# A change to a kernel

A Trainium2 kernel in raw Bass. Each change is traced through the code before it is run; then its result is given, and at the end why.

## The inputs

From the reference program:

~~~python
D_MODEL = 1024
BATCH = 1
SEQ = 1024
DEPTH = 2
DEC_BATCH = 1
DEC_SEQ = 32
PAST_LEN = 1024
CHUNK = 64
N_META = 16
Q_BLOCK = 128
GROUP_W = D_MODEL // 4
D_MIX = 4 * GROUP_W
H_A = 4
DK_A = GROUP_W // H_A
DV_A = GROUP_W // H_A
H_B = 4
HD_B = GROUP_W // H_B
FOX_BIAS_MEAN = 2.0
H_C = 4
HD_C = GROUP_W // H_C
H_IDX = 8
D_IDX = 32
TOP_K_MAX = 256
IDX_SCALE = (H_IDX * D_IDX) ** -0.5
H_D = 4
HD_D = GROUP_W // H_D
ROPE_BASE = 10000.0
EPS = 1e-6
SPLIT_SIZES = (
    GROUP_W, GROUP_W, GROUP_W, GROUP_W,
    GROUP_W, GROUP_W, GROUP_W, H_B, GROUP_W,
    GROUP_W, HD_C, HD_C, GROUP_W, H_IDX * D_IDX, D_IDX, H_IDX,
    GROUP_W, GROUP_W, GROUP_W, GROUP_W,
)
N_IN = sum(SPLIT_SIZES)
kernel_name = 'hymba_hgrn2_fox_dsa_retnet_stream'
_drawn_inputs = setup_inputs
def setup_inputs(seed: int = 0) -> dict:
    key = jax.random.key(seed)
    ks = jax.random.split(key, 17)
    nrm = lambda k, s, scale=1.0: jax.random.normal(k, s, jnp.float32) * scale
    return {
        'x_prompt': nrm(ks[0], (BATCH, SEQ, D_MODEL)),
        'x_sample': nrm(ks[1], (DEC_BATCH, DEC_SEQ, D_MODEL)),
        'state_hgrn': nrm(ks[2], (DEPTH, DEC_BATCH, H_A, DK_A, DV_A), 0.5),
        'cache_fox_k': nrm(ks[3], (DEPTH, DEC_BATCH, PAST_LEN, H_B, HD_B)),
        'cache_fox_v': nrm(ks[4], (DEPTH, DEC_BATCH, PAST_LEN, H_B, HD_B)),
        'cache_fox_logf': jax.nn.log_sigmoid(FOX_BIAS_MEAN + nrm(ks[5], (DEPTH, DEC_BATCH, PAST_LEN, H_B))),
        'cache_dsa_k': nrm(ks[6], (DEPTH, DEC_BATCH, PAST_LEN, HD_C)),
        'cache_dsa_v': nrm(ks[7], (DEPTH, DEC_BATCH, PAST_LEN, HD_C)),
        'cache_dsa_idx_k': nrm(ks[8], (DEPTH, DEC_BATCH, PAST_LEN, D_IDX)),
        'state_ret': nrm(ks[9], (DEPTH, DEC_BATCH, H_D, HD_D, HD_D), 0.5),
        'meta_tokens': nrm(ks[10], (N_META, D_MODEL)),
        'w_in': nrm(ks[11], (DEPTH, D_MODEL, N_IN), D_MODEL ** -0.5),
        'w_out': nrm(ks[12], (DEPTH, D_MIX, D_MODEL), D_MIX ** -0.5),
        'fox_bias': FOX_BIAS_MEAN + nrm(ks[13], (DEPTH, H_B), 0.5),
        'hgrn_lb': nrm(ks[14], (DEPTH, H_A * DK_A), 0.5),
        'norm_pre': 1.0 + nrm(ks[15], (DEPTH, D_MODEL), 0.05),
        'norm_post': 1.0 + nrm(ks[16], (DEPTH, D_MODEL), 0.05),
    }
def setup_inputs(seed=0):
    import zlib
    import numpy as np
    out = dict(_drawn_inputs(seed))
    spreads = {}
    factors = {}
    for name, (base, spread) in spreads.items():
        noise = np.random.default_rng([zlib.crc32(name.encode()), seed]).standard_normal(out[name].shape)
        drawn = base * np.exp(spread * noise) if base else spread * noise
        out[name] = __import__('jax').numpy.asarray(drawn.astype(out[name].dtype))
    for name, factor in factors.items():
        out[name] = (out[name] * factor).astype(out[name].dtype)
    return out
~~~

## The kernel

This version passes the check below. Parts that the changes do not touch are left out, as marked.

~~~python
from contextlib import ExitStack
import numpy as np
import concourse.bass as bass
from concourse import mybir
F32, BF16, U8, I32 = mybir.dt.float32, mybir.dt.bfloat16, mybir.dt.uint8, mybir.dt.int32
ALU = mybir.AluOpType
ACT = mybir.ActivationFunctionType
X = mybir.AxisListType.X
P = 128
D, DEPTH, SEQ, NS, META, PAST = 1024, 2, 1024, 32, 16, 1024
H, HD = 4, 64
NI, DI = 8, 32
# ... lines 13 to 15 left out
NT = 1 + SEQ // P
CH = D // P
HALF = 64
SMETA = HALF - META
NCACHE = PAST // P
N_IN = 4012
AQ, AF, AI, AG, BQ, BK, BV, BF, BG = 0, 256, 512, 768, 1024, 1280, 1536, 1792, 1796
CQ, CK, CV, CG, CIQ, CIK, CIW, DQ, DK, DV, DG = 2052, 2308, 2372, 2436, 2692, 2948, 2980, 2988, 3244, 3500, 3756
GROUPS = [(CIQ, DQ)] + [(c, min(c + 512, CIQ)) for c in range(BQ, CIQ, 512)] + [(c, c + 512) for c in (*range(0, BQ, 512), *range(DQ, N_IN, 512))]
NG = len(GROUPS)
# ... lines 26 to 30 left out
def constants():
# ... lines 32 to 52 left out
    rows = np.zeros((P, NT))
# ... lines 54 to 74 left out
    c0 = np.arange(HALF)
# ... lines 76 to 88 left out
    def pack(parts, dtype):
        at, where, cols = 0, {}, []
# ... lines 91 to 104 left out
def encoder(nc, ins, outs, cf_d, cb_d, cm_d, cf_at, cb_at, cm_at):
    (x_prompt, x_sample, state_hgrn, cache_fox_k, cache_fox_v, cache_fox_logf, cache_dsa_k, cache_dsa_v,
     cache_dsa_idx_k, state_ret, meta_tokens, w_in, w_out, fox_bias, hgrn_lb, norm_pre, norm_post) = ins
# ... lines 108 to 110 left out
    prj_d = nc.dram_tensor("projected", (NT * P, N_IN), F32, kind="Internal").ap()
    res_t = res_d.rearrange("(t p) n -> t p n", p=P)
    prj_t = prj_d.rearrange("(t p) n -> p t n", p=P)
    ctx = ExitStack()
    with ctx:
        def sb(name, shape, dt=F32):
            return ctx.enter_context(nc.sbuf_tensor(name, shape, dt))
        all_sems = []
        def sem(name):
# ... lines 120 to 125 stand in the diff
        def C(name):
            return cf[:, slice(*cf_at[name])]
        def CB(name):
            return cb[:, slice(*cb_at[name])]
        wring = sb("wring", [P, 2 * CH * 512])
        xnT_arena = sb("xnT_arena", [P, CH * NT * P])
# ... lines 132 to 142 left out
        ARENA = 21900
        arena = sb("arena", [P, ARENA])
        xnT = xnT_arena[:, :].rearrange("p (c n) -> p c n", c=CH)
        def carve(base, size):
            at = [0]
# ... lines 148 to 158 left out
        cut = carve(arena, ARENA)
        WMAX = width(NT - 1)
        UNITS = ["s"] + list(range(2, NT))
        uw = {"s": SW, **{t: width(t) for t in range(2, NT)}}
        score = {u: cut([uw[u]]) for u in UNITS}
# ... lines 164 to 174 left out
        idxc = cut([NCACHE, DI])
        ca = carve(xnT_arena, CH * NT * P)
        foxKT = ca([H, WMAX])
        foxV = ca([NT, H * HD])
        ptile = [ca([NT * P]) for _ in range(2)]
        pbuf = relu
        cn = carve(arena[:, sum(uw.values()) + 2 * WMAX:], ARENA - sum(uw.values()) - 2 * WMAX)
        dsaKT = cn([WMAX])
# ... lines 183 to 189 stand in the diff
        lf_all = cn([NT, H])
        lf_t1 = cn([NT, H])
        lf_t2 = cn([NT, H])
        lfc = cn([NCACHE, H])
        negc = cn([NCACHE + 1 + NT, H])
        run_c = cn([NCACHE + 1, H])
        run_p = cn([NT, H])
# ... lines 197 to 238 left out
        ps = ctx.enter_context(nc.psum_tensor("ps", [P, 8 * 512], F32))
# ... lines 240 to 242 left out
        jobs = [(g, t) for g in range(NG) for t in T_all]
        IJ = [(u, h) for u in UNITS for h in range(NI)]
        tile_of = lambda u: 0 if u == "s" else u
        AU = [(m, u) for m in ("fox", "dsa") for u in ["s"] + T_all]
        AJ = [(m, u, h) for m, u in AU for h in ([0] if u == "s" else range(H))]
        KS = {(m, u): ([(m, u, j) for j in range(NCACHE + 1)] if u == "s" else [(m, u, 0)]) for m, u in AU}
        KSL = [k for mu in AU for k in KS[mu]]
        FKS = [k for k in KSL if k[0] == "fox"]
# ... lines 251 to 253 left out
        ld_w = [sem(f"ld_w{i}") for i in range(2)]
        ld_w_slot, ld_w_at = ring(list(range(NG)) + ["out"], len(ld_w))
# ... lines 256 to 260 left out
        p_mm, p_mm_at = sem("p_mm"), steps(jobs)
        p_ev, p_ev_at = sem("p_ev"), steps(jobs)
        st_out = [sem(f"st_out{i}") for i in range(4)]
        st_out_slot, st_out_at = ring([j for j in jobs if j[0] > 0], len(st_out))
        IT = [("c", 0), ("c", 1), ("k", 0), ("k", 1), ("k", 2)] + [("q", u) for u in UNITS]
# ... lines 266 to 270 left out
        i_relu, i_relu_at = sem("i_relu"), steps(IJ)
        i_acc, i_acc_at = sem("i_acc"), steps(IJ)
        pen_done, pen_done_at = sem("pen_done"), steps(UNITS)
        lf_min, lf_ln, lf_ready, lf_sums, lf_negc = (sem(n) for n in ("lf_min", "lf_ln", "lf_ready", "lf_sums", "lf_negc"))
# ... lines 275 to 281 stand in the diff
        lb_diff, lb_exp = sem("lb_diff"), sem("lb_exp")
        ld_q = [sem(f"ld_q{i}") for i in range(2)]
        ld_q_slot, ld_q_at = ring(AU, len(ld_q))
        ka_ready, ka_ready_at = sem("ka_ready"), steps(["ones"] + FKS)
        def pieces_of(mu):
            m, u = mu
            if u == "s":
                return [(PAST, NS, 512 - NS)] + [(j * P, P, 512 + j * P) for j in range(NCACHE)]
            return [(0, HALF, 512 - HALF)] + [(HALF + P * j, P, 512 + P * j) for j in range(u)]
        def span(mu):
            cols = [(c, w) for _, w, c in pieces_of(mu)]
            return min(c for c, _ in cols), max(c + n for c, n in cols)
        def pt_groups(mu):
            ch = pieces_of(mu)
# ... lines 296 to 315 stand in the diff
        a_teA, a_teA_at = sem("a_teA"), steps([a for a in AT if evac_of[a] == "A"])
        a_teD, a_teD_at = sem("a_teD"), steps([a for a in AT if evac_of[a] == "D"])
        a_sc, a_sc_at = sem("a_sc"), steps(AJ)
        a_max, a_max_at = sem("a_max"), steps(AJ)
# ... lines 320 to 328 stand in the diff
        ld_res = [sem(f"ld_res{i}") for i in range(3)]
        ld_res_slot, ld_res_at = ring(T_all, len(ld_res))
        LEV = [(t, j) for t in T_all for j in (["ret", 0] + list(range(1, 6 if t == 0 else 8)))]
        EXPS = [k for k in LEV if k[1] not in ("ret", 0)]
        def pair(k):
            return 2 - 2 * ([j for t, j in LEV if t == k[0]].index(k[1]) % 2)
# ... lines 335 to 378 left out
        with nc.Block() as block:
            @block.sync
            def _(sp):
# ... lines 382 to 385 left out
                sp.dma_start(res_d[0:NS], x_sample[0]).then_inc(ld_init, 16)
# ... lines 387 to 389 left out
                sp.dma_start(res_d[NS:SMETA], arena[0:SMETA - NS, 0:D]).then_inc(ld_init, 16)
# ... lines 391 to 394 left out
            def _(dve):
# ... lines 396 to 402 left out
        with nc.Fori(0, DEPTH) as layer:
            at_layer = bass.ds(layer, 1)
            with nc.Block() as block:
                @block.sync
                def _(sp):
                    def per_layer(src, n):
                        return src[at_layer].broadcast_to([P, n])
                    def w_group(g):
                        a, b = GROUPS[g]
                        dst = wring[:, CH * 512 * (g % 2):CH * 512 * (g % 2) + CH * (b - a)].rearrange("p (c n) -> p c n", c=CH)
                        sp.dma_start(dst, w_in[at_layer, :, a:b].rearrange("o (c p) n -> p (o c) n", p=P)).then_inc(ld_w[ld_w_slot[g]], 16)
# ... lines 414 to 422 left out
                    sp.dma_start(idxc, cache_dsa_idx_k[at_layer, 0].rearrange("o (j p) d -> p (o j) d", p=P)).then_inc(ld_layer, 16)
# ... lines 424 to 427 left out
                    for g in range(2, G_ATT + 2):
                        sp.wait_ge(p_mm, p_mm_at[(g - 2, NT - 1)])
# ... lines 430 to 438 left out
                    sp.dma_start(lfc, cache_fox_logf[at_layer, 0].rearrange("o (j p) h -> p (o j) h", p=P)).then_inc(ld_fox, 16)
                    sp.dma_start(dsaKV, prj_t[:, :, CK:CK + 2 * HD]).then_inc(ld_dsa, 16)
                    sp.dma_start(dsaKc, cache_dsa_k[at_layer, 0].rearrange("o (j p) d -> p (o j) d", p=P)).then_inc(ld_dsa, 16)
                    sp.dma_start(dsaVc, cache_dsa_v[at_layer, 0].rearrange("o (j p) d -> p (o j) d", p=P)).then_inc(ld_dsa, 16)
# ... lines 443 to 472 stand in the diff
                            sp.wait_ge(a_tr, a_tr_at[("q",) + AU[n - 2]])
# ... lines 474 to 482 stand in the diff
                        shape = "o t h d -> (o t) (h d)" if n == 256 else "o t d -> (o t) d"
                        op, os_ = out_p[at_layer, 0].rearrange(shape), out_s[at_layer, 0].rearrange(shape)
                        sp.dma_start(op[0:META], prj_d[SMETA:HALF, col:col + n]).then_inc(st_misc, 16)
                        sp.dma_start(op[META:], prj_d[P:, col:col + n]).then_inc(st_misc, 16)
                        sp.dma_start(os_, prj_d[0:NS, col:col + n]).then_inc(st_misc, 16)
                        misc += 48
                    for s in range(4):
                        keys = [j for j in jobs if j[0] > 0 and st_out_slot[j] == s]
                        sp.wait_ge(st_out[s], st_out_at[keys[-1]])
                    sp.wait_ge(attend_end["A"], 1)
                    sp.wait_ge(attend_end["D"], 1)
                    sp.wait_ge(attend_end["P"], 1)
                    for s, src in ((s_hgrn, state_hgrn), (s_ret, state_ret)):
                        for e in range(2):
                            sp.dma_start(s[e * HD:(e + 1) * HD, 0, :, :],
                                         src[at_layer, 0].rearrange("o (g e) k v -> e k (o g) v", e=2)[e]).then_inc(st_init, 16)
                    def mix_loads(t):
# ... lines 500 to 503 left out
                        sp.dma_start(LA[t % 3], prj_d[r, 0:768].rearrange("p (a n) -> p a n", a=3)).then_inc(ld_mix[ld_mix_slot[t]], 16)
                        sp.dma_start(LD[t % 3], prj_d[r, DQ:DQ + 768].rearrange("p (a n) -> p a n", a=3)).then_inc(ld_mix[ld_mix_slot[t]], 16)
                        for i, col in enumerate((AG, BG, CG, DG)):
                            sp.dma_start(LG[t % 3][:, i, :], prj_d[r, col:col + 256]).then_inc(ld_mix[ld_mix_slot[t]], 16)
# ... lines 508 to 539 left out
                def _(pe):
                    mm, tr = nc.tensor.matmul, nc.tensor.transpose
# ... lines 542 to 551 left out
                    def project(g, t, free):
                        a, b = GROUPS[g]
                        k = jobs.index((g, t))
                        if t == 0:
                            pe.wait_ge(ld_w[ld_w_slot[g]], ld_w_at[g])
# ... lines 557 to 562 left out
                        o.then_inc(p_mm, 1)
# ... lines 564 to 567 left out
                    def index_turn(n):
                        what, i = IT[n]
# ... lines 570 to 574 left out
                                o = tr(bank(b, P * g, P), idxtok[:, tile_of(i), g * P:(g + 1) * P], C("ident"))
# ... lines 576 to 582 left out
                    for n, (u, h) in enumerate(IJ):
# ... lines 584 to 589 left out
                        rows = NS if u == "s" else P
# ... lines 591 to 597 left out
                    def forget_sums():
# ... lines 599 to 606 left out
                        mm(sums(NCACHE, 1, NS), C("sum1")[:, 0:NS], run_c[:, NCACHE], start=False, stop=True)
                        mm(sums(NCACHE + 1, 1), C("tri0"), lf_all[:, 0, :], start=True, stop=True)
                        mm(sums(NCACHE + 2, NT - 1), C("tri1"), flat(lf_all[:, 1:]), start=True, stop=False)
                        o = mm(sums(NCACHE + 2, NT - 1), C("sum1"), flat(run_p[:, 1:]), start=False, stop=True)
                        o.then_inc(lf_sums, 1)
                    for k in range(NT, len(jobs)):
                        project(*jobs[k], jobs[k - 6] if k >= NT + 6 else None)
# ... lines 614 to 637 stand in the diff
                                pe.wait_ge(ld_dsa, 48)
# ... lines 639 to 651 stand in the diff
                        if h == 0:
                            pe.wait_ge(a_teA, a_teA_at[("q",) + mu])
# ... lines 654 to 660 stand in the diff
                        for key, w, col in sorted(pieces_of(mu)):
                            col += base
                            if runs and runs[-1][0] + runs[-1][1] == key and runs[-1][2] + runs[-1][1] == col and col % 512:
                                runs[-1][1] += w
                            else:
                                runs.append([key, w, col])
                        for key, w, col in runs:
# ... lines 668 to 673 left out
                            else:
# ... lines 675 to 679 left out
                                if m == "dsa" and u >= 2:
                                    adds.append((CB("identb"), pen[u][:, key:key + w], 0, w))
                            if u == "s":
                                for hh in range(H):
                                    o = mm(ps[32 * hh:32 * hh + 32, col:col + w], qt[:, hh, 0:NS], kt[:, hh if m == "fox" else 0, key:key + w],
                                           start=True, stop=not adds, skip_group_check=True)
                            else:
                                o = mm(ps[:, col:col + w], qt[:, h, :], kt[:, h if m == "fox" else 0, key:key + w], start=True, stop=not adds, skip_group_check=True)
# ... lines 688 to 714 stand in the diff
                                else:
                                    v = dsaVc[:, i - 1, :] if i else dsaKV[0:NS, 0, HD:2 * HD]
                                    o = mm(ps[:, o0:o0 + HD], pt, v, start=(i == 0), stop=(i == len(ch) - 1), skip_group_check=True)
                            else:
                                v = foxV[0:w, i, h * HD:(h + 1) * HD] if m == "fox" else dsaKV[0:w, i, HD:2 * HD]
                                o = mm(ps[:, o0:o0 + HD], pt, v, start=(i == 0), stop=(i == len(ch) - 1), skip_group_check=True)
                        o.then_inc(a_pv, 1)
                    pe.wait_ge(lf_negc, 1)
                    pe.wait_ge(pad_keys, 1)
# ... lines 724 to 732 stand in the diff
                    pe.wait_ge(attend_end["D"], 1)
                    hp = lambda h: (HD * (h % 2), HD * (h % 2) + HD)
                    pe.wait_ge(ld_w[ld_w_slot["out"]], ld_w_at["out"])
                    def project_out(t, first, stop):
# ... lines 737 to 822 left out
                def copy_p(copy, a, te, own_sem, own):
                    _, m, u, h, g = a
# ... lines 825 to 828 left out
                    at = 4 * g * P
# ... lines 830 to 841 left out
                def _(act):
                    own = [0]
                    A = nc.scalar.activation
# ... lines 845 to 876 left out
                    act.dma_start(dsa_idx_k_p[at_layer, 0, 0:META].rearrange("o t d -> (o t) d"), idxtok[SMETA:HALF, 0, 256:256 + DI]).then_inc(st_misc, 16)
                    act.dma_start(dsa_idx_k_p[at_layer, 0, META:].rearrange("o (j p) d -> p (o j) d", p=P), idxtok[:, 1:, 256:256 + DI]).then_inc(st_misc, 16)
                    act.dma_start(dsa_idx_k_s[at_layer, 0].rearrange("o t d -> (o t) d"), idxtok[0:NS, 0, 256:256 + DI]).then_inc(st_misc, 16)
                    def index_evac(n):
                        what, i = IT[n]
                        act.wait_ge(i_tr, i_tr_at[IT[n]])
                        b = 6 + n % 2
                        if what == "q":
                            if UNITS.index(i) >= 2:
                                act.wait_ge(i_sc, i_sc_at[(UNITS[UNITS.index(i) - 2], NI - 1)])
                            for r in range(4):
                                rows = slice(DI * r, DI * r + DI)
# ... lines 889 to 893 left out
                        elif i == 0:
                            nc.scalar.copy(ikTs[:, PAST:SW], bank(b, 0, NS)).then_inc(act_own, one_more(own))
# ... lines 896 to 905 left out
                    for n, (u, h) in enumerate(IJ):
                        if h == 0 and 6 + n // NI < len(IT):
                            index_evac(6 + n // NI)
                        rows = NS if u == "s" else P
# ... lines 910 to 912 left out
                        A(relu[n % 2][0:rows, 0:uw[u]], ps[0:rows, 1536 * (n % 2):1536 * (n % 2) + uw[u]], ACT.Relu).then_inc(i_relu, 1)
                    for k in range(NT, len(jobs)):
                        evacuate(k)
                        if jobs[k] == (G_ATT + 1, NT - 1):
                            act.wait_ge(lf_min, 1)
                            A(lf_t1, lf_all, ACT.Abs).then_inc(act_own, one_more(own))
                            act.wait_ge(act_own, own[0])
                            A(lf_t1, lf_t1, ACT.Exp, scale=-1.0).then_inc(act_own, one_more(own))
                            act.wait_ge(act_own, own[0])
                            A(lf_t1, lf_t1, ACT.Ln, bias=C("one")).then_inc(lf_ln, 1)
                        if jobs[k] == (NG - 2, NT - 1):
                            act.wait_ge(lf_sums, 1)
                            cs = ps[:, 7 * 512:7 * 512 + H * (NCACHE + 1 + NT)].rearrange("p (i h) -> p i h", h=H)
                            nc.scalar.mul(negc[:, 0:NCACHE], cs[:, 0:NCACHE], -1.0).then_inc(act_own, one_more(own))
                            nc.scalar.mul(negc[0:NS, NCACHE], cs[0:NS, NCACHE], -1.0).then_inc(act_own, one_more(own))
                            nc.scalar.mul(negc[:, NCACHE + 1:], cs[:, NCACHE + 1:], -1.0).then_inc(act_own, one_more(own))
                            act.wait_ge(act_own, own[0])
                            nc.scalar.copy(oss, C("one")).then_inc(lf_negc, 1)
                    act.wait_ge(lf_ready, 1)
                    act.dma_start(fox_logf_p[at_layer, 0, 0:META].rearrange("o t h -> (o t) h"), lf_all[SMETA:HALF, 0, :]).then_inc(st_logf, 16)
                    act.dma_start(fox_logf_p[at_layer, 0, META:].rearrange("o (j p) h -> p (o j) h", p=P), lf_all[:, 1:, :]).then_inc(st_logf, 16)
                    act.dma_start(fox_logf_s[at_layer, 0].rearrange("o t h -> (o t) h"), lf_all[0:NS, 0, :]).then_inc(st_logf, 16)
                    def turn_evac(a):
                        b = tbank[a]
                        act.wait_ge(a_tr, a_tr_at[a])
                        if a[0] == "k":
                            _, m, u, j = a
                            rows = NS if u == "s" and j == NCACHE else P
                            col = (P * j if u == "s" else max(0, width(u - 1))) if u != 0 else 0
                            n_ = HALF if u == 0 else rows
                            if m == "fox":
                                o = nc.scalar.copy(foxKT[0:HD + 1, :, col:col + n_], ps[0:HD + 1, 512 * b:512 * b + 512].rearrange("p (h n) -> p h n", h=H)[:, :, 0:n_])
                            else:
                                o = nc.scalar.copy(dsaKT[0:HD, col:col + n_], ps[0:HD, 512 * b:512 * b + n_])
                        elif a[0] == "q":
                            kd = HD + 1 if a[1] == "fox" else HD
                            o = nc.scalar.mul(QT[unit_no[a[1:]] % 2][0:kd], ps[0:kd, 512 * b:512 * b + 512].rearrange("p (h n) -> p h n", h=H), HD ** -0.5)
                        else:
                            if job_no[a[1:4]] >= 2:
                                act.wait_ge(a_pv, a_pv_at[AJ[job_no[a[1:4]] - 2]])
                            copy_p(nc.scalar.copy, a, a_teA, act_own, own)
                            return
                        o.then_inc(a_teA, 1)
                    def exp(m, u, h):
                        mu, n = (m, u), job_no[(m, u, h)]
                        act.wait_ge(a_max, a_max_at[(m, u, h)])
                        lo, hi = span(mu)
                        s, base = n % 4, 1536 * (n % 2)
                        A(pbuf[n % 2][:, 0:hi - lo], ps[:, base + lo:base + hi], ACT.Exp, bias=mneg[:, s:s + 1], accum_out=rsum[:, s:s + 1]).then_inc(a_exp, 1)
                    act.wait_ge(pad_keys, 1)
# ... lines 963 to 974 stand in the diff
                    act.wait_ge(st_logf, 48)
                    nc.scalar.copy(oss, C("one")).then_inc(attend_end["A"], 1)
                    act.wait_ge(attend_end["A"], 1)
                    act.wait_ge(attend_end["D"], 1)
                    act.wait_ge(attend_end["P"], 1)
                    act.wait_ge(a_pv, a_pv_at[AJ[-1]])
                    def start_forget(t):
                        act.wait_ge(ld_mix[ld_mix_slot[t]], ld_mix_at[t] * 6)
                        A(sig[t % 2], LA[t % 3][:, 1, :], ACT.Exp, scale=-1.0).then_inc(x_sig, 1)
                    def start_gates(t):
# ... lines 985 to 987 left out
                        A(e, LG[t % 3].rearrange("p a b -> p (a b)"), ACT.Exp, scale=-1.0).then_inc(act_own, one_more(own))
                        act.wait_ge(act_own, own[0])
                        A(e, e, ACT.Identity, bias=C("one")).then_inc(x_eg, 1)
                    def log_forget(t):
# ... lines 992 to 994 left out
                        A(lfA[t % 2], sig[t % 2], ACT.Ln).then_inc(x_lf, 1)
                    def norm_out(t):
# ... lines 997 to 999 left out
                        A(sq_out, bank(4, 0, D), ACT.Square, accum_out=oss).then_inc(act_own, one_more(own))
                        act.wait_ge(act_own, own[0])
                        A(orr, oss, ACT.Ln, scale=1.0 / D, bias=C("eps")).then_inc(act_own, one_more(own))
                        act.wait_ge(act_own, own[0])
                        A(orr, orr, ACT.Exp, scale=-0.5).then_inc(x_or, 1)
                    def norm_heads(t):
                        act.wait_ge(x_hs, x_hs_at[t])
                        A(hr, hs, ACT.Ln, scale=1.0 / HD, bias=C("eps")).then_inc(act_own, one_more(own))
                        act.wait_ge(act_own, own[0])
                        A(hr, hr, ACT.Exp, scale=-0.5).then_inc(x_hr, 1)
# ... lines 1010 to 1017 left out
                    for t in T_all:
# ... lines 1019 to 1023 left out
                        A(expb, bank(0, 0, 256), ACT.Exp).then_inc(act_own, one_more(own))
                        A(kex, bank(0, 256, 256), ACT.Exp).then_inc(x_eb, 1)
# ... lines 1026 to 1029 left out
                        for i in range(8):
                            if i < len(exps):
# ... lines 1032 to 1039 left out
                                A(ev[:, :, 0], dv[:, :, 0], ACT.Exp, scale=-1.0).then_inc(act_own, one_more(own))
                                A(ev[:, :, 1], dv[:, :, 1], ACT.Exp).then_inc(x_E, 1)
# ... lines 1042 to 1056 left out
                        nc.scalar.copy(oAD.rearrange("p (k e) d -> p e k d", e=2),
                                                ps[:, 6 * 512:].rearrange("p (e x) -> p e x", e=2)[:, :, 0:256].rearrange("p e (k d) -> p e k d", d=HD)).then_inc(act_own, one_more(own))
# ... lines 1059 to 1065 left out
                def _(dve):
# ... lines 1067 to 1092 left out
                    V.tensor_copy(ikrep[:, 0:NCACHE], idxc[:, :, None, :].broadcast_to([P, NCACHE, 4, DI])).then_inc(dve_own, one_more(own))
                    V.tensor_copy(ikrep[:, NCACHE:], idxtok[:, :, None, 256:256 + DI].broadcast_to([P, NT, 4, DI])).then_inc(i_rep, 1)
                    V.tensor_scalar(iw16[:, :, :], idxtok[:, :, NIX - NI:NIX], (NI * DI) ** -0.5, None, ALU.mult).then_inc(dve_own, one_more(own))
                    dve.wait_ge(dve_own, own[0])
                    for n, (u, h) in enumerate(IJ):
                        rows = NS if u == "s" else P
# ... lines 1099 to 1108 left out
                    for u in UNITS[1:]:
                        V.memset(score[u][:, 0:SMETA], -BIG).then_inc(dve_own, one_more(own))
                        V.memset(score[u][0:HALF, uw[u] - HALF:], -BIG).then_inc(dve_own, one_more(own))
# ... lines 1112 to 1115 left out
                    def count(op, thr, into):
                        for i, u in enumerate(UNITS):
                            r = rows_of(u)
                            th_ = thr if isinstance(thr, float) else thr[r, i:i + 1]
                            V.tensor_scalar(cmp_out[r, (i % 2) * WMAX:(i % 2) * WMAX + uw[u]], score[u][r], th_, 0.0, op, ALU.add, accum_out=into[r, i:i + 1]).then_inc(dve_own, one_more(own))
# ... lines 1121 to 1127 left out
                    V.tensor_tensor(kp8, neg8, C("flipk"), ALU.mult).then_inc(dve_own, one_more(own))
                    dve.wait_ge(dve_own, own[0])
                    V.tensor_scalar(kp8, kp8, float(TOP), None, ALU.add).then_inc(dve_own, one_more(own))
                    for i, u in enumerate(UNITS):
                        V.tensor_scalar(score[u][rows_of(u)], score[u][rows_of(u)], sg8[rows_of(u), i:i + 1], None, ALU.mult).then_inc(dve_own, one_more(own))
# ... lines 1133 to 1145 left out
                    for i, u in enumerate(UNITS):
                        V.tensor_scalar(score[u][rows_of(u)], score[u][rows_of(u)], sg8[rows_of(u), i:i + 1], None, ALU.mult).then_inc(dve_own, one_more(own))
                    dve.wait_ge(dve_own, own[0])
                    for i, u in enumerate(UNITS):
# ... lines 1150 to 1152 left out
                        V.tensor_scalar(keep, score[u][r], thr8[r, i:i + 1], 0.0, ALU.is_gt, ALU.add, accum_out=gcnt8[r, i:i + 1]).then_inc(dve_own, one_more(own))
                        V.tensor_scalar(equal, score[u][r], thr8[r, i:i + 1], None, ALU.is_equal).then_inc(dve_own, one_more(own))
# ... lines 1155 to 1163 left out
                        o.then_inc(pen_done, 1)
                        dve.wait_ge(pen_done, pen_done_at[u])
                    dve.wait_ge(p_mm, p_mm_at[jobs[-1]])
                    V.memset(foxKT[HALF:], 0.0).then_inc(pad_keys, 1)
# ... lines 1168 to 1174 stand in the diff
                            for h in range(H):
                                r = slice(32 * h, 32 * h + 32)
                                if h == H - 1:
                                    dve.wait_ge(dve_own, own[0])
                                src = ps[r, o0 + (HD * h if m == "fox" else 0):o0 + (HD * h if m == "fox" else 0) + HD]
                                o = V.tensor_scalar(o_bc[0:NS, 0, c0 + HD * h:c0 + HD * h + HD], src, rinv[r, n % 4:n % 4 + 1], None, ALU.mult)
                                if h < H - 1:
                                    o.then_inc(dve_own, one_more(own))
                            o.then_inc(a_o, 1)
                        else:
                            r = slice(32, HALF) if u == 0 else slice(0, P)
                            o = V.tensor_scalar(o_bc[r, u, c0 + HD * h:c0 + HD * h + HD], ps[r, o0:o0 + HD], rinv[r, n % 4:n % 4 + 1], None, ALU.mult)
                            o.then_inc(a_o, 1)
                    for what, key in PLAN:
                        if what == "score":
                            m, u, h = key
                            n = job_no[key]
                            dve.wait_ge(a_sc, a_sc_at[key])
# ... lines 1193 to 1205 stand in the diff
                    V.memset(ors, 1.0).then_inc(attend_end["D"], 1)
                    dve.wait_ge(attend_end["A"], 1)
                    dve.wait_ge(attend_end["D"], 1)
# ... lines 1209 to 1232 left out
                    def residual(t):
# ... lines 1234 to 1236 left out
                        if t == 0:
                            V.tensor_tensor(ors, orr, C("live"), ALU.mult).then_inc(dve_own, one_more(own))
# ... lines 1239 to 1254 left out
                    for t in T_all:
# ... lines 1256 to 1274 left out
                        V.tensor_tensor(QbD, QKD[:, 0], C("gq" + v), ALU.mult).then_inc(dve_own, one_more(own))
                        V.memset(attA, 0.0).then_inc(dve_own, one_more(own))
                        dve.wait_ge(dve_own, own[0])
                        def take(k):
                            dve.wait_ge(x_lv, x_lv_at[k])
                            if k != levels[0]:
                                dve.wait_ge(x_cp, x_cp_at[LEV[LEV.index(k) - 1]])
# ... lines 1282 to 1338 left out
                def _(pool):
# ... lines 1340 to 1350 left out
                    nc.gpsimd.memset(QA[0][:, :, HD:HD + 1], HD ** 0.5).then_inc(pool_own, one_more(own))
                    nc.gpsimd.memset(QA[1][:, :, HD:HD + 1], HD ** 0.5).then_inc(ka_ready, 1)
                    pool.wait_ge(ka_ready, ka_ready_at["ones"])
# ... lines 1354 to 1370 left out
                    nc.gpsimd.tensor_scalar(run_p[:, 1], lf_all[:, 0], C("sum0")[:, 0:1], None, ALU.mult).then_inc(pool_own, one_more(own))
                    for t in range(1, NT - 1):
                        pool.wait_ge(pool_own, own[0])
                        nc.gpsimd.tensor_tensor(run_p[:, t + 1], run_p[:, t], lf_all[:, t], ALU.add).then_inc(pool_own, one_more(own))
                    pool.wait_ge(pool_own, own[0])
# ... lines 1376 to 1385 stand in the diff
                    pool.wait_ge(attend_end["D"], 1)
                    pool.wait_ge(attend_end["P"], 1)
                    G = nc.gpsimd
                    half = HD // 2
                    def rotate(t):
                        pool.wait_ge(ld_mix[ld_mix_slot[t]], ld_mix_at[t] * 6)
                        cosv = C("cos")[:, t * half:(t + 1) * half][:, None, :].broadcast_to([P, 4 * H, half])
# ... lines 1393 to 1403 left out
                        G.tensor_tensor(kendD[t % 2].rearrange("p (h d) -> p h d", h=H), rp[:, H:].rearrange("p h a d -> p h (a d)"),
                                        C("gk0" if t == 0 else "gk1")[:, :, None].broadcast_to([P, H, HD]), ALU.mult).then_inc(x_rope, 1)
# ... lines 1406 to 1431 left out
        with nc.Block() as block:
            @block.sync
            def _(sp):
                sp.dma_start(y_prompt[0], res_d[P:]).then_inc(ld_const, 16)
                sp.dma_start(y_sample[0], res_d[0:NS]).then_inc(ld_const, 16)
# ... lines 1437 to 1444 left out
def kernel(**inputs):
# ... lines 1446 to 1449 left out
    for name in _INS:
        arrays[f"in_{name}"] = np.ascontiguousarray(inputs[name])
        args.append(nc.dram_tensor(f"in_{name}", arrays[f"in_{name}"].shape, F32, kind="ExternalInput").ap())
    res = [nc.dram_tensor(f"out_{i}", shape, F32, kind="ExternalOutput").ap() for i, shape in enumerate(_OUTS)]
    consts, where = [], []
    for name, (array, at) in zip(("const_a", "const_b", "const_c"), constants()):
        arrays[name] = array
        consts.append(nc.dram_tensor(name, array.shape, F32, kind="ExternalInput").ap())
# ... lines 1458 to 1461 left out
~~~

## The check

Each version is built for the chip and then run in the instruction-level simulator with its race detector on. The run must end, and the outputs must be finite and agree with the reference within bounds. A version can fail by a data race, a semaphore race, a deadlock, NaN or inf, wrong values, a read of memory that it has not written, or a refusal by the build. The simulator fills memory that was never written with NaN and refuses most reads of bytes that still belong to an earlier tile.

## Change 1, to the kernel above

~~~diff
--- before.py
+++ after.py
@@ -120,6 +120,7 @@
             s = ctx.enter_context(nc.semaphore(name))
             all_sems.append(s)
             return s
+        NKA = 5
         cf = sb("cf", [P, cf_d.shape[1]])
         cb = sb("cb", [P, cb_d.shape[1]], BF16)
         cm = sb("cm", [P, cm_d.shape[1]], U8)
@@ -183,7 +184,7 @@
         dsaKV = cn([NT, 2 * HD])
         dsaKc = cn([NCACHE, HD])
         dsaVc = cn([NCACHE, HD])
-        KA = [cn([H, HD + 1]) for _ in range(2)]
+        KA = [cn([H, HD + 1]) for _ in range(NKA)]
         QA = [cn([H, HD + 1]) for _ in range(2)]
         QT = [cn([H, P]) for _ in range(2)]
         blog = cn([NT, H])
@@ -275,7 +276,7 @@
         lf_run = sem("lf_run")
         ld_fox = sem("ld_fox")
         ld_dsa = sem("ld_dsa")
-        ld_k = [sem(f"ld_k{i}") for i in range(2)]
+        ld_k = [sem(f"ld_k{i}") for i in range(NKA)]
         ld_k_slot, ld_k_at = ring(FKS, len(ld_k))
         ld_v = sem("ld_v")
         st_logf = sem("st_logf")
@@ -296,20 +297,35 @@
             return [ch[i:i + 4] for i in range(0, len(ch), 4)]
         AT = []
         def plan_attend():
-            seq = []
-            for n, (m, u, h) in enumerate(AJ):
-                if h == 0:
-                    seq += [("prep", (m, u))]
-                seq += [("score", (m, u, h))]
+            turns = {mu: [("k",) + k for k in KS[mu]] + [("q",) + mu] for mu in AU}
+            seq = [("prep", a) for a in turns[AU[0]]] + [("score", AJ[0])]
+            waiting = []
+            for n, job in enumerate(AJ):
+                mine = [j for j in AJ if j[:2] == job[:2]]
+                at = AU.index(job[:2])
+                if job == mine[0] and at + 1 < len(AU):
+                    waiting = list(turns[AU[at + 1]])
+                some = -(-len(waiting) // (len(mine) - mine.index(job)))
+                now, waiting = waiting[:some], waiting[some:]
+                if n + 1 < len(AJ) and AJ[n + 1][:2] == job[:2]:
+                    seq.append(("score", AJ[n + 1]))
+                    seq += [("prep", a) for a in now]
+                    seq.append(("turn", job))
+                else:
+                    seq.append(("turn", job))
+                    seq += [("prep", a) for a in now]
+                    if n + 1 < len(AJ):
+                        seq.append(("score", AJ[n + 1]))
                 if n > 0:
-                    seq += [("pv", AJ[n - 1])]
+                    seq.append(("pv", AJ[n - 1]))
             return seq + [("pv", AJ[-1])]
         PLAN = plan_attend()
+        job_no = {j: i for i, j in enumerate(AJ)}
+        unit_no = {u: i for i, u in enumerate(AU)}
         for what, key in PLAN:
             if what == "prep":
-                AT.extend(("k",) + k for k in KS[key])
-                AT.append(("q",) + key)
-            elif what == "pv":
+                AT.append(key)
+            elif what == "turn":
                 AT.extend(("p",) + key + (g,) for g in range(len(pt_groups(key[:2]))))
         evac_of = {a: ("D" if a[0] == "p" and a[-1] % 2 == 0 else "A") for a in AT}
         a_tr, a_tr_at = sem("a_tr"), steps(AT)
@@ -320,9 +336,9 @@
         a_exp, a_exp_at = sem("a_exp"), steps(AJ)
         a_pv, a_pv_at = sem("a_pv"), steps(AJ)
         a_o, a_o_at = sem("a_o"), steps(AJ)
-        tbank = {a: 6 + i % 2 for i, a in enumerate(AT)}
-        job_no = {j: i for i, j in enumerate(AJ)}
-        unit_no = {u: i for i, u in enumerate(AU)}
+        preps = [a for a in AT if a[0] != "p"]
+        tbank = {a: (6 + preps.index(a) % 2 if a[1:3] == AU[0] else 6) if a[0] != "p" else 3 * (job_no[a[1:4]] % 2) + a[4] for a in AT}
+        before = {a: ([b for b in preps[:preps.index(a)] if tbank[b] == tbank[a]] or [None])[-1] for a in preps}
         attend_end = {e: sem(f"attend_end_{e}") for e in "ADP"}
         ld_mix = [sem(f"ld_mix{i}") for i in range(3)]
         ld_mix_slot, ld_mix_at = ring(T_all, len(ld_mix))
@@ -443,30 +459,23 @@
                     for g in range(G_ATT + 2, NG):
                         sp.wait_ge(p_mm, p_mm_at[(g - 2, NT - 1)])
                         w_group(g)
-                    for t in (NG - 2, NG - 1):
-                        sp.wait_ge(p_mm, p_mm_at[(t, NT - 1)])
-                    sp.dma_start(wring[:, :].rearrange("p (c n) -> p c n", c=CH),
-                                 w_out[at_layer].rearrange("o (c p) n -> p (o c) n", p=P)).then_inc(ld_w[ld_w_slot["out"]], 16)
                     sp.wait_ge(ka_ready, ka_ready_at["ones"])
                     nk = 0
                     for n, mu in enumerate(AU):
                         m, u = mu
-                        if mu == ("fox", "s"):
-                            sp.dma_start(foxV[:, 0:NCACHE, :], cache_fox_v[at_layer, 0].rearrange("o (j p) h d -> p (o j) (h d)", p=P)).then_inc(ld_v, 16)
-                            sp.dma_start(foxV[0:NS, NCACHE, :], prj_d[0:NS, BV:BV + 256]).then_inc(ld_v, 16)
                         for k in KS[mu] if m == "fox" else []:
-                            if nk >= 2:
-                                sp.wait_ge(a_tr, a_tr_at[("k",) + FKS[nk - 2]])
+                            if nk >= NKA:
+                                sp.wait_ge(a_tr, a_tr_at[("k",) + FKS[nk - NKA]])
                             j = k[2]
                             if u == "s" and j < NCACHE:
                                 src = cache_fox_k[at_layer, 0, j * P:(j + 1) * P].rearrange("o p h d -> (o p) h d")
-                                dst = KA[nk % 2][:, :, 0:HD]
+                                dst = KA[nk % NKA][:, :, 0:HD]
                             elif u == "s":
                                 src = prj_d[0:NS, BK:BK + 256].rearrange("p (h d) -> p h d", h=H)
-                                dst = KA[nk % 2][0:NS, :, 0:HD]
+                                dst = KA[nk % NKA][0:NS, :, 0:HD]
                             else:
                                 src = prj_d[u * P:(u + 1) * P, BK:BK + 256].rearrange("p (h d) -> p h d", h=H)
-                                dst = KA[nk % 2][:, :, 0:HD]
+                                dst = KA[nk % NKA][:, :, 0:HD]
                             sp.dma_start(dst, src).then_inc(ld_k[ld_k_slot[k]], 16)
                             nk += 1
                         if n >= 2:
@@ -474,9 +483,17 @@
                         t = tile_of(u)
                         col = BQ if m == "fox" else CQ
                         sp.dma_start(QA[n % 2][:, :, 0:HD], prj_d[t * P:(t + 1) * P, col:col + 256].rearrange("p (h d) -> p h d", h=H)).then_inc(ld_q[ld_q_slot[mu]], 16)
-                        if mu == ("fox", 0):
+                        if mu == ("fox", "s"):
+                            sp.wait_ge(p_mm, p_mm_at[jobs[-1]])
+                            sp.dma_start(foxV[:, 0:NCACHE, :], cache_fox_v[at_layer, 0].rearrange("o (j p) h d -> p (o j) (h d)", p=P)).then_inc(ld_v, 16)
+                            sp.dma_start(foxV[0:NS, NCACHE, :], prj_d[0:NS, BV:BV + 256]).then_inc(ld_v, 16)
+                        if mu == ("fox", 1):
                             sp.wait_ge(a_pv, a_pv_at[("fox", "s", 0)])
                             sp.dma_start(foxV, prj_t[:, :, BV:BV + 256]).then_inc(ld_v, 16)
+                            for t in (NG - 2, NG - 1):
+                                sp.wait_ge(p_mm, p_mm_at[(t, NT - 1)])
+                            sp.dma_start(wring[:, :].rearrange("p (c n) -> p c n", c=CH),
+                                         w_out[at_layer].rearrange("o (c p) n -> p (o c) n", p=P)).then_inc(ld_w[ld_w_slot["out"]], 16)
                     misc = 48
                     for out_p, out_s, col, n in ((fox_k_p, fox_k_s, BK, 256), (fox_v_p, fox_v_s, BV, 256),
                                                  (dsa_k_p, dsa_k_s, CK, HD), (dsa_v_p, dsa_v_s, CV, HD)):
@@ -614,24 +631,18 @@
                         if jobs[k] == (NG - 2, 0):
                             forget_sums()
                     pe.wait_ge(p_ev, p_ev_at[jobs[-1]])
-                    def turn_free(a):
-                        i = AT.index(a)
-                        if i >= 2:
-                            prev = AT[i - 2]
-                            if evac_of[prev] == "A":
-                                pe.wait_ge(a_teA, a_teA_at[prev])
-                            else:
-                                pe.wait_ge(a_teD, a_teD_at[prev])
-                    def prep(mu):
-                        m, u = mu
-                        for k in KS[mu]:
-                            a = ("k",) + k
-                            turn_free(a)
-                            b, rows = tbank[a], (NS if u == "s" and k[2] == NCACHE else P)
+                    def prepare(a):
+                        m, u = a[1:3]
+                        if before[a] is not None:
+                            pe.wait_ge(a_teA, a_teA_at[before[a]])
+                        b = tbank[a]
+                        if a[0] == "k":
+                            k = a[1:]
+                            rows = NS if u == "s" and k[2] == NCACHE else P
                             if m == "fox":
                                 pe.wait_ge(ka_ready, ka_ready_at[k])
                                 pe.wait_ge(ld_k[ld_k_slot[k]], ld_k_at[k])
-                                ka = KA[FKS.index(k) % 2]
+                                ka = KA[FKS.index(k) % NKA]
                                 for h in range(H):
                                     o = tr(ps[0:HD + 1, 512 * b + P * h:512 * b + P * h + rows], ka[0:rows, h, :], C("ident")[0:rows, 0:rows])
                             else:
@@ -639,13 +650,18 @@
                                 src = dsaKc[:, k[2], :] if u == "s" and k[2] < NCACHE else dsaKV[0:rows, tile_of(u), 0:HD]
                                 o = tr(ps[0:HD, 512 * b:512 * b + rows], src, C("ident")[0:rows, 0:rows])
                             o.then_inc(a_tr, 1)
-                        a = ("q",) + mu
-                        turn_free(a)
-                        pe.wait_ge(ld_q[ld_q_slot[mu]], ld_q_at[mu])
-                        kd = HD + 1 if m == "fox" else HD
-                        for h in range(H):
-                            o = tr(ps[0:kd, 512 * tbank[a] + P * h:512 * tbank[a] + P * h + P], QA[unit_no[mu] % 2][:, h, 0:kd], C("ident"))
-                        o.then_inc(a_tr, 1)
+                        else:
+                            mu = (m, u)
+                            pe.wait_ge(ld_q[ld_q_slot[mu]], ld_q_at[mu])
+                            kd = HD + 1 if m == "fox" else HD
+                            for h in range(H):
+                                o = tr(ps[0:kd, 512 * b + P * h:512 * b + P * h + P], QA[unit_no[mu] % 2][:, h, 0:kd], C("ident"))
+                            o.then_inc(a_tr, 1)
+                    def turned(job):
+                        for te, te_at, e in ((a_teA, a_teA_at, "A"), (a_teD, a_teD_at, "D")):
+                            mine = [g for g in range(len(pt_groups(job[:2]))) if evac_of[("p",) + job + (g,)] == e]
+                            if mine:
+                                pe.wait_ge(te, te_at[("p",) + job + (mine[-1],)])
                     def scores(m, u, h):
                         mu, n = (m, u), job_no[(m, u, h)]
                         base = 1536 * (n % 2)
@@ -654,7 +670,7 @@
                             if m == "dsa" and (u == "s" or u >= 2):
                                 pe.wait_ge(pen_done, pen_done_at[u])
                         if n >= 2:
-                            pe.wait_ge(a_o, a_o_at[AJ[n - 2]])
+                            turned(AJ[n - 2])
                         qt = QT[unit_no[mu] % 2]
                         kt = foxKT if m == "fox" else dsaKT[:, None, :]
                         runs = []
@@ -688,27 +704,27 @@
                             for i, (lhs, rhs, at, n_) in enumerate(adds):
                                 o = mm(ps[:, col + at:col + at + n_], lhs, rhs, start=False, stop=(i == len(adds) - 1), skip_group_check=True)
                         o.then_inc(a_sc, 1)
-                    def values(m, u, h):
+                    def turn(m, u, h):
                         mu, n = (m, u), job_no[(m, u, h)]
                         lo, _ = span(mu)
                         pe.wait_ge(a_exp, a_exp_at[(m, u, h)])
                         for g, chunk in enumerate(pt_groups(mu)):
                             a = ("p", m, u, h, g)
-                            turn_free(a)
                             for i, (key, w, col) in enumerate(chunk):
                                 col -= lo
                                 o = tr(ps[0:w, 512 * tbank[a] + P * i:512 * tbank[a] + P * i + P], pbuf[n % 2][:, col:col + w], C("ident"))
                             o.then_inc(a_tr, 1)
-                        for te, te_at, e in ((a_teA, a_teA_at, "A"), (a_teD, a_teD_at, "D")):
-                            mine = [g for g in range(len(pt_groups(mu))) if evac_of[("p", m, u, h, g)] == e]
-                            if mine:
-                                pe.wait_ge(te, te_at[("p", m, u, h, mine[-1])])
+                    def values(m, u, h):
+                        mu, n = (m, u), job_no[(m, u, h)]
+                        turned((m, u, h))
+                        if n >= 1:
+                            pe.wait_ge(a_o, a_o_at[AJ[n - 1]])
                         if m == "fox" and h == 0:
                             pe.wait_ge(ld_v, 32 if u == "s" else 48)
                         ch = pieces_of(mu)
                         for i, (key, w, _) in enumerate(ch):
                             pt = ptile[n % 2][0:w, P * i:P * i + P]
-                            o0 = 1536 * (n % 2)
+                            o0 = 7 * 512
                             if u == "s":
                                 if m == "fox":
                                     o = mm(ps[:, o0:o0 + 256], pt, foxV[0:w, i - 1 if i else NCACHE, :], start=(i == 0), stop=(i == len(ch) - 1), skip_group_check=True)
@@ -724,9 +740,11 @@
                     pe.wait_ge(pad_rest, 1)
                     for what, key in PLAN:
                         if what == "prep":
-                            prep(key)
+                            prepare(key)
                         elif what == "score":
                             scores(*key)
+                        elif what == "turn":
+                            turn(*key)
                         else:
                             values(*key)
                     pe.wait_ge(attend_end["A"], 1)
@@ -963,12 +981,10 @@
                     act.wait_ge(pad_rest, 1)
                     for what, key in PLAN:
                         if what == "prep":
-                            for k in KS[key]:
-                                turn_evac(("k",) + k)
-                            turn_evac(("q",) + key)
+                            turn_evac(key)
                         elif what == "score":
                             exp(*key)
-                        else:
+                        elif what == "turn":
                             for g in range(len(pt_groups(key[:2]))):
                                 if evac_of[("p",) + key + (g,)] == "A":
                                     turn_evac(("p",) + key + (g,))
@@ -1168,7 +1184,7 @@
                     def finish(m, u, h):
                         n = job_no[(m, u, h)]
                         dve.wait_ge(a_pv, a_pv_at[(m, u, h)])
-                        o0, c0 = 1536 * (n % 2), 0 if m == "fox" else 256
+                        o0, c0 = 7 * 512, 0 if m == "fox" else 256
                         V.reciprocal(rinv[:, n % 4:n % 4 + 1], rsum[:, n % 4:n % 4 + 1]).then_inc(dve_own, one_more(own))
                         dve.wait_ge(dve_own, own[0])
                         if u == "s":
@@ -1193,13 +1209,13 @@
                             lo, hi = span((m, u))
                             s, base = n % 4, 1536 * (n % 2)
                             V.tensor_reduce(mneg[:, s:s + 1], ps[:, base + lo:base + hi], X, ALU.max, negate=True).then_inc(a_max, 1)
-                        elif what == "pv":
-                            m, u, h = key
-                            for g in range(len(pt_groups((m, u)))):
+                        elif what == "turn":
+                            for g in range(len(pt_groups(key[:2]))):
                                 a = ("p",) + key + (g,)
                                 if evac_of[a] == "D":
                                     dve.wait_ge(a_tr, a_tr_at[a])
                                     copy_p(V.tensor_copy, a, a_teD, dve_own, own)
+                        elif what == "pv":
                             finish(*key)
                     dve.wait_ge(a_o, a_o_at[AJ[-1]])
                     dve.wait_ge(dve_own, own[0])
@@ -1376,10 +1392,10 @@
                     nc.gpsimd.memset(small[:, 85:86], 0.0).then_inc(lf_run, 1)
                     pool.wait_ge(lf_negc, 1)
                     for n, k in enumerate(FKS):
-                        if n >= 2:
-                            pool.wait_ge(a_tr, a_tr_at[("k",) + FKS[n - 2]])
+                        if n >= NKA:
+                            pool.wait_ge(a_tr, a_tr_at[("k",) + FKS[n - NKA]])
                         rows = NS if k[1] == "s" and k[2] == NCACHE else P
-                        nc.gpsimd.tensor_copy(KA[n % 2][0:rows, :, HD:HD + 1], negc[0:rows, n, :][:, :, None]).then_inc(ka_ready, 1)
+                        nc.gpsimd.tensor_copy(KA[n % NKA][0:rows, :, HD:HD + 1], negc[0:rows, n, :][:, :, None]).then_inc(ka_ready, 1)
                     pool.wait_ge(ka_ready, ka_ready_at[FKS[-1]])
                     nc.gpsimd.memset(small[:, 84:85], 0.0).then_inc(attend_end["P"], 1)
                     pool.wait_ge(attend_end["A"], 1)
~~~

### Trace

1. Hunks in order.
 - NKA = 5.
 - `KA` grows from 2 to 5 buffers in `cn`.
 - `ld_k` has 5 semaphores.
 - `plan_attend` now emits single preps, a new "turn" item, and pv one job late. `AT` follows it; `job_no` and `unit_no` move up.
 - `tbank`: p transposes go to banks 3*(n%2)+g; preps go to 6/7 for `AU[0]` and to 6 after. `before` is new.
 - SP: `w_out` and both `foxV` loads move; KA slots are nk % NKA.
 - PE: `prep` becomes `prepare`; `values` splits into `turn` and `values`; `turned` is new; pv output goes to column 3584 (bank 7).
 - ACT and DVE follow the new plan. Pool KA slots are n % NKA.

2. Space. `uw` sums to 1056 + (7*64 + 128*35) = 5984; 2*WMAX = 2176; `cn` has 21900-8160 = 13740 floats. Printed items: dsaKT 1088, dsaKV 1152, dsaKc and dsaVc 1024, KA 5*260 = 1300, QA 520, QT 1024, and about 350 of small ones: near 6460. Growth is 780 floats. Lines 197-238 are left out, so the full total cannot be formed; the printed part leaves about 7280.

3. The plan by hand. AJ[0] = (fox,s,0). Start: 9 k preps, the q prep, score 0. n=0: the unit has one job, so turn 0, then k and q of (fox,0), score 1. n=1 (fox,0,0): score 2, prep k of (fox,1), turn 1, pv 0. n=2: score 3, prep q of (fox,1), turn 2, pv 1. n=4 (last h): nothing waits, so turn 4, score 5, pv 3. For (fox,8) the next unit (dsa,s) has 10 preps: 3, 3, 2, 2 over four jobs, the last two before its score. The last trip gives turn, pv AJ[-2], then pv AJ[-1]. Every job gets one score, turn and pv.

4. Do the semaphore counts match each engine's order? `AT` takes prep keys and turn groups in PLAN order. PE increments `a_tr` in that order; ACT walks PLAN and evacuates all preps and odd g; DVE takes even g. `steps` therefore agrees with all three.

5. Transposes over score banks. `turn` n first does `pe.wait_ge(a_exp, ...)`. exp n waited on `a_max` n, so both readers of banks 3*(n%2).. are finished. (fox,8) has 9 pieces, hence 3 groups, banks base+0..2; span 448..1536 fits too. DVE reads g 0 and 2, ACT reads g 1, PE moves to another bank each group. PSUM collisions count by bank × quadrant, as the Trainium skill's PSUM page says; none share here. Next writer: scores n+2 calls `turned(AJ[n])`, waiting for both evacuators. Closed.

6. Bank 7. Forget sums are read by ACT before `lf_negc`, which PE waits on. Preps 1,3,5,7,9 of `AU[0]` use it; number 9 is q, and scores of h 0 wait `a_teA` at q, so all five are evacuated before pv 0. Later, pv n waits `a_o` of n-1, whose finish read the bank. One accumulation group is open at a time, so `first_mm` clearing the whole bank harms no other group.

7. Bank 6. Preps from index 10 wait `a_teA` of `before[a]`: 10 waits for 8, 11 for 10. The first two preps have None; `p_ev` of the last job was waited on. Nothing else uses bank 6.

8. Buffers with a later pv. `ptile[n%2]`: ACT waits `a_pv` n-2; DVE has run finish n-2 in trip n-1 before its turn n copies. PE pv n calls `turned` on itself. `pbuf[n%2]`: exp n needs score n, which waits on copies of turn n-2. `mneg` slot n%4: reduce n follows score n, after exp n-2 completed, so exp n-4 is over. `rsum` slot: exp n needs reduce n, which DVE issues after finish n-3, and finish n-4 waited on `dve_own` after its reciprocal. All ordered.

9. Early key preparation. Could it overwrite keys in use? The (fox,0) copy goes to columns 0:64 after exp of (fox,s), so its scores are complete. (fox,1) writes 64:192 while unit 0 reads 0:64; (fox,8) writes 960:1088 while unit 7 reads up to 960. dsaKT for "s" is filled while only fox runs; (dsa,0) writes after the dsa s exp. QT[(unit+1)%2] is replaced once the previous unit's exps are past on ACT. Disjoint or ordered.

10. KA ring. FKS has 18 entries. Load nk=5 waits `a_tr` of FKS[0]; nk=17 waits FKS[12]. Pool waits likewise and writes only column HD. PE waits both `ka_ready` and `ld_k`. Slot 3 at key 8 holds 32 rows and the transpose reads rows 0:32. A semaphore's second load is issued after PE consumed the first, so counts cannot mix.

11. SP order and deadlock. KA loads now start without the last `p_mm` waits. KA is in `arena`, not `xnT_arena`; the stores of BK columns must be complete, and the load of `prj_t[:, :, CK:...]` stands just above, with its waits in left-out lines 430-438. SP stops at nk=5 until PE transposes FKS[0]; PE needs `w_group` loads already issued, `p_ev`, `lf_negc` and the pads, none of which shows a need for `w_out`. `foxV` lies in the xnT arena and is preceded by `wait_ge(p_mm, p_mm_at[jobs[-1]])`. PE needs `ld_v` 32 only at pv 0, which SP reaches after the last key of "s" and QA.

12. Second foxV load, at (fox,1). Before its wait on `a_pv` of (fox,s,0), SP has issued the k and q loads of (fox,1). PE reaches pv 0 at n=1, needing only k of (fox,1). pv 1 then waits 48, which the load supplies. Then `w_out` waits `p_mm`, already met; `wring` is free. No cycle; PE waits for `w_out` only after attention.

13. Do the enlarged KA bytes alias index-phase scratch still live when the earlier DMA lands? `ka_ready["ones"]` follows Pool's memset of QA, right beside KA; Pool's waits in lines 1340-1350 are left out. dsaKc and dsaVc are loaded just below KA before. The printed lines give no conflicting user.

14. End of phase: SP waits `attend_end` A, D, P; DVE waited the last `a_o`, so pv and DMAs into KA and QA are consumed before mix loads.

15. Weighing: no fault follows from printed lines. The riskiest new access is the p transpose into score banks, closed by the `a_exp` wait before it and `turned(AJ[n - 2])` after it. The remaining doubt is the earlier KA load over arena scratch. The forecast is a pass.

Verdict before the run: it passes the check (chance of passing: 82 in 100).

### Result

The version passed the check.

## Why change 1 passed

A near version deadlocked:

~~~text
DeadlockException: Deadlock detected!
simulate(): machine quiescent with 43 timeline(s) still parked — deadlock:
  core 0 I-1693: parked on SemWait { wait: SyncWait { sync_type: semaphore, id: 136, ant_name: Some("ld_k0"), wait_mode: sem_ge_imm, wait_value: Some(48), wait_reg: None }, receive_overhead_ns: 29 }
  core 0 I-276: parked on SemWait { wait: SyncWait { sync_type: semaphore, id: 154, ant_name: Some("a_pv"), wait_mode: sem_ge_imm, wait_value: Some(1), wait_reg: None }, receive_overhead_ns: 0 }
[cut]
~~~

From that version to this one:

~~~diff
--- before.py
+++ after.py
@@ -488,5 +488,5 @@
                             sp.dma_start(foxV[:, 0:NCACHE, :], cache_fox_v[at_layer, 0].rearrange("o (j p) h d -> p (o j) (h d)", p=P)).then_inc(ld_v, 16)
                             sp.dma_start(foxV[0:NS, NCACHE, :], prj_d[0:NS, BV:BV + 256]).then_inc(ld_v, 16)
-                        if mu == ("fox", 0):
+                        if mu == ("fox", 1):
                             sp.wait_ge(a_pv, a_pv_at[("fox", "s", 0)])
                             sp.dma_start(foxV, prj_t[:, :, BV:BV + 256]).then_inc(ld_v, 16)
~~~

The riskiest spot is the order on the SP queue around the second `foxV` load. `sp.wait_ge(a_pv, a_pv_at[("fox", "s", 0)])` blocks every later DMA that SP issues. The new plan delays pv 0: at n = 1 PE does score 2, then the k prep of `("fox", 1)`, then turn 1, and only then pv 0. SP must therefore issue that k load before it waits. The line `if mu == ("fox", 1):` stands after the k and q loads of that unit, so it does.

The near version had `if mu == ("fox", 0):`. Key `("fox", 1, 0)` has index 10 in `FKS`, slot 10 % 5 = 0, and is the third load on that slot (indices 0, 5, 10), so its count is 48. The message shows exactly `ld_k0` awaited at 48 and `a_pv` awaited at 1. The first is likely PE in `prepare`, the second likely SP before `foxV`; each waits for the other.

Moving the load later is safe for PE too: pv 1 is the first to need `ld_v` at 48, and it follows pv 0. The rule comes from the code, where SP waits in program order, and the message confirms it.

On a chip. No chip run of this version is shown, and a pass in the simulator leaves that open.

The trace in hindsight. The forecast was right. Step 12 decided it: it saw that pv 0 needs the k of (fox,1) and that SP issues that load before its `a_pv` wait. One claim is false. Step 7: "Nothing else uses bank 6" is wrong as worded; `index_evac` reads `b = 6 + n % 2`, and the mixing phase reads `ps[:, 6 * 512:]`, both outside attention. The recounts hold: 5984, 13740, 780, the 3, 3, 2, 2 split, and 18 keys. Step 2 (total space), step 11 (store waits) and step 13 (KA over arena scratch, Pool's earlier waits) rested on left-out lines. The pass settles these for the checker: the build found space and no race was reported.

To carry over. When a software pipeline puts the next unit's preparation ahead of the previous job's last step, check each wait on that last step in the DMA queue: every load of that same queue which the moved preparation needs must be issued before it.
